# A change to a kernel

A Trainium2 kernel in raw Bass. Each change is traced through the code before it is run; then its result is given, and at the end why.

## The inputs

From the reference program:

~~~python
D_MODEL = 1024
BATCH = 1
SEQ = 512
DEPTH = 1
D_RNN = 1280
N_RNN_BLOCKS = 10
RNN_BLOCK = D_RNN // N_RNN_BLOCKS
RNN_CONV_WIDTH = 4
LRU_C = 8.0
N_HEADS = 8
HEAD_DIM = 128
D_ATTN = N_HEADS * HEAD_DIM
Q_BLOCK = 128
D_FF = 3 * D_MODEL
FFN_CONV_WIDTH = 3
RMS_EPS = 1e-6
SPLIT_SIZES = (D_RNN, D_RNN, D_ATTN, D_ATTN, D_ATTN, N_HEADS, 2 * D_MODEL)
D_IN = sum(SPLIT_SIZES)
N_MOD = 6
kernel_name = "hybrid_rglru_fox_convffn_adaln"
_drawn_inputs = setup_inputs
def setup_inputs(seed: int = 0) -> dict:
    key = jax.random.key(seed)
    ks = iter(jax.random.split(key, 40))
    nrm = lambda shape, s: jax.random.normal(next(ks), shape, jnp.float32) * s
    L = DEPTH
    a0 = jax.random.uniform(next(ks), (L, D_RNN), jnp.float32, 0.9, 0.999)
    return {
        "x": nrm((BATCH, SEQ, D_MODEL), 1.0),
        "c": nrm((BATCH, D_MODEL), 1.0),
        "w_ada": nrm((L, D_MODEL, N_MOD * D_MODEL), D_MODEL ** -0.5),
        "b_ada": nrm((L, N_MOD * D_MODEL), 0.01),
        "g_norm1": 1.0 + nrm((L, D_MODEL), 0.02),
        "w_in": nrm((L, D_MODEL, D_IN), D_MODEL ** -0.5),
        "w_rnn_conv": nrm((L, RNN_CONV_WIDTH, D_RNN), RNN_CONV_WIDTH ** -0.5),
        "b_rnn_conv": nrm((L, D_RNN), 0.01),
        "w_lru_a": nrm((L, N_RNN_BLOCKS, RNN_BLOCK, RNN_BLOCK), RNN_BLOCK ** -0.5),
        "b_lru_a": nrm((L, D_RNN), 0.01),
        "w_lru_i": nrm((L, N_RNN_BLOCKS, RNN_BLOCK, RNN_BLOCK), RNN_BLOCK ** -0.5),
        "b_lru_i": nrm((L, D_RNN), 0.01),
        "lru_lambda": jnp.log(a0) - jnp.log1p(-a0),
        "b_fgate": 3.0 + nrm((L, N_HEADS), 0.1),
        "w_proj_rnn": nrm((L, D_RNN, D_MODEL), D_RNN ** -0.5),
        "w_proj_attn": nrm((L, D_ATTN, D_MODEL), D_ATTN ** -0.5),
        "w_out": nrm((L, D_MODEL, D_MODEL), D_MODEL ** -0.5),
        "g_norm2": 1.0 + nrm((L, D_MODEL), 0.02),
        "w_ffn_up": nrm((L, D_MODEL, 2 * D_FF), D_MODEL ** -0.5),
        "w_ffn_conv": nrm((L, FFN_CONV_WIDTH, D_FF), FFN_CONV_WIDTH ** -0.5),
        "b_ffn_conv": nrm((L, D_FF), 0.01),
        "w_ffn_down": nrm((L, D_FF, D_MODEL), D_FF ** -0.5),
        "w_ada_final": nrm((D_MODEL, 2 * D_MODEL), D_MODEL ** -0.5),
        "b_ada_final": nrm((2 * D_MODEL,), 0.01),
        "g_final": 1.0 + nrm((D_MODEL,), 0.02),
    }
def setup_inputs(seed=0):
    import zlib
    import numpy as np
    out = dict(_drawn_inputs(seed))
    spreads = {}
    factors = {'b_ada': 3.691,
     'g_norm1': 5.088,
     'b_rnn_conv': 8.0,
     'b_lru_a': 35.389,
     'b_lru_i': 31.582,
     'b_fgate': 64.0,
     'g_norm2': 4.952,
     'b_ffn_conv': 37.322,
     'b_ada_final': 5.46,
     'g_final': 9.714}
    for name, (base, spread) in spreads.items():
        noise = np.random.default_rng([zlib.crc32(name.encode()), seed]).standard_normal(out[name].shape)
        drawn = base * np.exp(spread * noise) if base else spread * noise
        out[name] = __import__('jax').numpy.asarray(drawn.astype(out[name].dtype))
    for name, factor in factors.items():
        out[name] = (out[name] * factor).astype(out[name].dtype)
    return out
~~~

## The kernel

This version passes the check below. Parts that the changes do not touch are left out, as marked.

~~~python
import concourse.bass as bass
from concourse import mybir
from contextlib import ExitStack
FP32 = mybir.dt.float32
F32R = mybir.dt.float32r
BF16 = mybir.dt.bfloat16
ACT = mybir.ActivationFunctionType
ALU = mybir.AluOpType
AX_X = mybir.AxisListType.X
ds = bass.ds
P = 128
T = 512
NB = T // P
D = 1024
KD = D // P
DR = 1280
NR = DR // P
H = 8
# ... lines 19 to 23 left out
RING = 2
ARENA_KB = 206
COL_XR, COL_GR = 0, DR
COL_Q = 2 * DR
COL_K, COL_V = COL_Q + D, COL_Q + 2 * D
COL_FL = COL_Q + 3 * D
COL_MR = COL_FL + H
COL_MA = COL_MR + D
C_RNN = 0
C_MIX = C_RNN + NR
C_ATT = C_MIX + 2 * KD
C_PRA = C_ATT + 4 * H // 2
# ... lines 36 to 53 left out
def hybrid_block(nc, x, c, w_ada, b_ada, g_norm1, w_in, w_rnn_conv, b_rnn_conv, w_lru_a, b_lru_a,
# ... lines 55 to 58 left out
    with ctx:
# ... lines 60 to 64 left out
        def at(name, kb, shape, dtype=FP32):
            return nc.alloc_sbuf_tensor_at(name, shape, dtype, offset=base + int(kb * KB))
        HI, LO = 0, 1
        h = at("h", 0, [P, 2, KD, T], F32R)
        wsplit = at("wsplit", 32, [P, RING, 2, 2048], F32R)
        wraw = at("wraw", 64, [P, RING, 2048])
        yrnn = at("yrnn", 80, [P, 2, NR, T], F32R)
        qk = at("qk", 80, [P, 2, 2, 2, T], F32R)
# ... lines 73 to 81 left out
        ev = at("ev", 132, [P, 2, T])
# ... lines 83 to 98 left out
        merged_a = at("merged_a", 144, [P, KD, T])
# ... lines 100 to 105 left out
        vh = at("vh", 170, [P, 2, NB, 2 * P], F32R)
# ... lines 107 to 117 left out
        act_x = at("act_x", 144, [P, 4, 2, T], F32R)
        bc = at("bc", 178, [P, 3, D])
        g_rows = at("g_rows", 190, [P, D])
# ... lines 121 to 128 stand in the diff
        ones = at("ones", 200.5, [P, P])
        identb = at("identb", 201, [P, P], BF16)
        maskb = at("maskb", 201.25, [P, P], BF16)
# ... lines 132 to 140 stand in the diff
        cact, csig, ccol = cols(0, KD), cols(8, KD), cols(152, KD)
        gs1 = cols(16, KD)
# ... lines 143 to 146 left out
        lam_a, lam_e, lam_t, lam_u, lam_p = (cols(56 + NR * j, NR) for j in range(5))
# ... lines 148 to 155 left out
        ps = ctx.enter_context(nc.psum_tensor("ps", [P, 8, T], FP32))
        nF_dram = nc.dram_tensor("nF_dram", [H, T], FP32).ap()
        w_in_v = w_in[0].rearrange("(k p) n -> p k n", p=P)
        w_ada_v = w_ada[0].rearrange("(k p) n -> p k n", p=P)
        w_adf_v = w_ada_final.rearrange("(k p) n -> p k n", p=P)
        w_pr_v = w_proj_rnn[0].rearrange("(k p) n -> p k n", p=P)
# ... lines 162 to 171 left out
        small_loaded = sem("small_loaded")
        x_loaded = [sem(f"x_loaded{b}") for b in range(NB)]
        w_loaded = [sem(f"w_loaded{s}") for s in range(RING)]
# ... lines 175 to 183 left out
        nF_stored = sem("nF_stored")
# ... lines 185 to 189 left out
        w_hi = sem("w_hi")
        w_lo = sem("w_lo")
        w_used = sem("w_used")
        tile0 = sem("tile0")
        newton_step = sem("newton_step")
        consts = sem("consts")
# ... lines 196 to 218 left out
        fw_hi = sem("fw_hi")
        fw_lo = sem("fw_lo")
        fl_mm = sem("fl_mm")
        fl_step = sem("fl_step")
        fl_act = sem("fl_act")
        nFq_mm = sem("nFq_mm")
# ... lines 225 to 236 left out
        q_done = sem("q_done")
        sqrt_done = sem("sqrt_done")
# ... lines 239 to 241 left out
        y_part = sem("y_part")
        sigr_done = sem("sigr_done")
        mixa_done = sem("mixa_done")
        siga_done = sem("siga_done")
        att_hi = sem("att_hi")
        att_lo = sem("att_lo")
# ... lines 248 to 300 left out
        def landed(c0, i=0, stride=2):
            return 16 * (c0 // 2 + 1) + 8 * stride * i
        def whole(c0, i=0, stride=2):
            return c0 + RING + 1 + stride * i
        def first(c0, i=0, stride=2):
            return c0 + 1 - (2 * KD if c0 >= C_ATT - 4 else 0) - (2 if c0 >= C_UP else 0) + stride * i
# ... lines 307 to 312 stand in the diff
        P_AT = [0, P, 3 * P, 6 * P]
        PT_EVAC = [(5, 0, 4 * P, 0), (6, 0, 4 * P, 4 * P), (4, 2 * P, 2 * P, 8 * P)]
        PT_AT = {0: (5, 0, 0), 1: (6, 0, 4 * P), 3: (6, 3 * P, 7 * P), 2: (4, 2 * P, 8 * P)}
        SCALE = float(P) ** -0.5
# ... lines 317 to 326 left out
        def _(sp):
            def load(c0, i, src, k, n, stride=2):
                s = c0 % 2
                sp.wait_ge(w_lo, c0 + 1 + stride * i)
                sp.dma_start(wraw[:, s, 0:k * n].rearrange("p (k n) -> p k n", k=k), src)\
                  .then_inc(w_loaded[s], 16)
# ... lines 333 to 339 left out
            def cols_of(v, col, n):
                return v[:, :, ds(col, n)]
# ... lines 342 to 355 left out
            def rows(a, r0, src, n):
                sp.dma_start(vrows[r0:r0 + n, a], src).then_inc(vec_loaded, 16)
# ... lines 358 to 367 left out
            load_half(wraw[:, 1], COL_GR, 0, wh_loaded[1])
            load_half(wraw[:, 0], COL_XR + 256, 0, wh_loaded[0])
            for n in range(4, 8):
                load_first(n)
            load_half(wraw_r0, COL_XR, 1, wr0_loaded[1])
# ... lines 373 to 379 stand in the diff
            sp.wait_ge(ada_mm, 2)
            load_lru(ds(0, 2))
            load(C_RNN + 1, 1, cols_of(w_in_v, COL_GR + 256, 256), KD, 256)
            sp.wait_ge(lru_lo, 2)
            load_lru(ds(2, 2))
            with sp.Fori(2, NR // 2) as i:
                load(C_RNN, i, cols_of(w_in_v, COL_XR + 256 * i, 256), KD, 256)
                load(C_RNN + 1, i, cols_of(w_in_v, COL_GR + 256 * i, 256), KD, 256)
                sp.wait_ge(lru_lo, 1 + i)
# ... lines 389 to 397 stand in the diff
            def load_nF(i4):
# ... lines 399 to 415 stand in the diff
                sp.wait_ge(s_add, 2 * i4)
                load_nF(i4)
            for i in range(1, H // 2):
                load_step(4 * i)
                if i < H // 2 - 1:
                    load_ada2(2 * i + 4)
            load(C_PRA - 1, 0, cols_of(w_in_v, COL_MA + 768, 256), KD, 256)
# ... lines 423 to 426 left out
            sp.wait_ge(pv_mm, H)
# ... lines 428 to 430 left out
            sp.wait_ge(w_used, whole(C_PRA + 3))
            sp.dma_start(x1_nat[:, :, :], x_v).then_inc(xr_loaded, 16)
# ... lines 433 to 477 left out
        def _(ae):
            def hi(c0, i=0, n=2048, stride=2):
                s = c0 % 2
                ae.wait_ge(w_loaded[s], landed(c0, i, stride))
                ae.wait_ge(w_used, c0 + 1 + stride * i)
                ae.activation(wsplit[:, s, HI, 0:n], wraw[:, s, 0:n], ACT.Copy).then_inc(w_hi, 1)
# ... lines 484 to 565 left out
            def gelus(i):
                if i > 1:
                    ae.wait_ge(y_part, 4 * i - 4)
                for t in range(2):
                    if t == 0:
                        ae.wait_ge(tile0, first(C_RNN + 1, i))
                    else:
                        ae.wait_ge(w_used, whole(C_RNN + 1, i))
# ... lines 574 to 582 left out
            def gates_sqrt(i):
                for t in range(2):
                    ae.wait_ge(q_done, 2 * i + t + 1)
                    ae.activation(ev[:, t], ev[:, t], ACT.Sqrt).then_inc(sqrt_done, 1)
            ae.wait_ge(h_lo, KD)
# ... lines 588 to 596 stand in the diff
            conv_first(1, 1)
            hi(C_RNN + 2, 1)
# ... lines 599 to 604 left out
            for i in range(2, NR // 2):
                gelus(i - 1)
                hi(C_RNN + 1, i)
# ... lines 608 to 610 left out
                gates_exp(i - 1, 0)
                gates_exp(i - 1, 1)
# ... lines 613 to 645 stand in the diff
                    ae.wait_ge(w_used, whole(c0, i, 4))
                ae.activation(qk[:, t, which, HI], ps[:, t, :], ACT.Copy,
                              scale=SCALE if which == 0 else 1.0).then_inc(att_hi, 1)
            def v_hi(i, half):
                if half == 0:
                    ae.wait_ge(tile0, first(C_ATT + 2, i, 4))
                else:
# ... lines 653 to 658 stand in the diff
                else:
                    ae.wait_ge(w_used, whole(C_ATT - 1, i, 4))
                ae.activation(sig_a[:, 2 * (i - 1) + t], ps[:, t, :], ACT.Sigmoid).then_inc(siga_done, 1)
# ... lines 662 to 667 left out
            def probs_hi(i, t):
                for g, (bank, a, n, to) in enumerate(PT_EVAC):
                    ae.wait_ge(t_mm, 6 * (i - 1) + 3 * t + g + 1)
                    ae.activation(pt[:, HI, to:to + n], ps[:, bank, a:a + n], ACT.Copy).then_inc(pt_hi, 1)
            def y_hi(i, t):
                ae.wait_ge(pv_mm, 2 * (i - 1) + t + 1)
                ae.activation(yatt[:, HI, 2 * (i - 1) + t], ps[:, 7, :], ACT.Copy).then_inc(ya_hi, 1)
            def att_step(i):
# ... lines 676 to 686 left out
                hi(C_ATT + 2, i, stride=4)
                y_hi(i, 1)
                qk_hi(i, 0, 1)
                qk_hi(i, 1, 1)
                hi(C_ATT + 3, i, stride=4)
# ... lines 692 to 705 stand in the diff
            hi(C_PRA)
            exps(last, 0)
# ... lines 708 to 711 left out
            hi(C_PRA + 1)
# ... lines 713 to 817 left out
        def _(ve):
            F = FP32
            def lo(c0, i=0, n=2048, stride=2):
                s = c0 % 2
                ve.wait_ge(w_hi, c0 + 1 + stride * i)
                ve.tensor_tensor(wsplit[:, s, LO, 0:n], wraw[:, s, 0:n],
                                 wsplit[:, s, HI, 0:n].bitcast(F), ALU.subtract).then_inc(w_lo, 1)
# ... lines 825 to 881 left out
            def ada2(idx, k0, k1):
                ada_some(idx, k0, k1, ada2_raw, ada2_acc)
            def ada2_halves(idx):
                ada_halves(idx, ada2_acc, ada2_split)
# ... lines 886 to 931 left out
            def lam_do(ins):
                nonlocal lam_n
                ins.then_inc(lam_step, 1)
                lam_n += 1
                ve.wait_ge(lam_step, lam_n)
            def lam_times(d):
                lam_do(ve.tensor_tensor(lam_p, lam_p, lam_u, ALU.mult))
                lam_do(ve.tensor_scalar(lam_p, lam_p, 2.0 / d, None, ALU.add))
            def lam_first():
                ve.wait_ge(lam_exp, 1)
                lam_do(ve.tensor_scalar(lam_t, lam_e, 2.0, None, ALU.add))
                lam_do(ve.reciprocal(lam_t, lam_t))
                lam_do(ve.tensor_tensor(lam_t, lam_t, lam_e, ALU.mult))
                lam_do(ve.tensor_tensor(lam_u, lam_t, lam_t, ALU.mult))
# ... lines 946 to 954 stand in the diff
                lam_do(ve.tensor_scalar(sp_m8, lam_p, -LRU_C, None, ALU.mult))
                lam_do(ve.tensor_scalar(sp_p4, lam_p, LRU_C / 2, None, ALU.mult))
                assert lam_n == LAM_STEPS
            def lo_half(n, split, raw, half):
                ve.wait_ge(w_hi if half else wh_hi, n + 1)
                sl = slice(1024 * half, 1024 * half + 1024)
                ve.tensor_tensor(split[:, LO, sl], raw[:, sl], split[:, HI, sl].bitcast(F),
                                 ALU.subtract).then_inc(w_lo if half else wh_lo, 1)
            def h_low(k):
                ve.wait_ge(h_hi, k + 1)
                ve.tensor_tensor(h[:, LO, k], htmp[:, k % 2], h[:, HI, k].bitcast(F), ALU.subtract).then_inc(h_lo, 1)
# ... lines 966 to 975 left out
            lo_half(1, wsplit[:, 1], wraw[:, 1], 0)
# ... lines 977 to 980 left out
            ada_first_sums(1, 0, range(4, KD))
            lo_half(2, wsplit[:, 0], wraw[:, 0], 0)
# ... lines 983 to 989 stand in the diff
            h_low(6)
            h_low(7)
            lo_half(2, wsplit[:, 0], wraw[:, 0], 1)
            def conv(i, t):
                ve.wait_ge(conv0, 2 * i + t + 1)
                xt = xc[i % 2][:, t]
                for d in range(1, 4):
# ... lines 997 to 999 left out
                    ve.scalar_tensor_tensor(xt[:, d:T], ps[:, t if i else 4 + t, 0:T - d], vec[:, col:col + 1],
                                            xt[:, d:T], ALU.mult, ALU.add).then_inc(conv_tap, 1)
# ... lines 1002 to 1032 left out
            def recur(i, t):
# ... lines 1034 to 1036 left out
                ve.tensor_tensor(i_[:, t], ev[:, t], i_[:, t], ALU.mult).then_inc(u_done, 1)
# ... lines 1038 to 1040 left out
            def y_split(i, t):
# ... lines 1042 to 1046 left out
                ve.tensor_copy(yrnn[:, HI, 2 * i + t], g_[:, t]).then_inc(y_part, 1)
                ve.wait_ge(y_part, 4 * i + 2 * t + 1)
                ve.tensor_tensor(yrnn[:, LO, 2 * i + t], g_[:, t], yrnn[:, HI, 2 * i + t].bitcast(F),
                                 ALU.subtract).then_inc(y_part, 1)
            lru_low(0)
            conv(0, 0)
# ... lines 1053 to 1061 stand in the diff
            conv(1, 1)
            lru_low(1)
            xr_split(1, 0)
            xr_split(1, 1)
            lo(C_RNN + 2, 1)
# ... lines 1067 to 1072 left out
            for i in range(2, NR // 2):
# ... lines 1074 to 1084 left out
                if i == NR // 2 - 1:
                    lo(C_MIX + 1, 0, KD * P)
                y_split(i - 1, 0)
                y_split(i - 1, 1)
# ... lines 1089 to 1133 stand in the diff
                  .then_inc(att_lo, 1)
            def v_lo(i, half):
                ve.wait_ge(att_hi, 5 + half + 6 * i)
                sl = slice(2 * half, 2 * half + 2)
# ... lines 1138 to 1143 stand in the diff
                for turn, qb in enumerate(S_ORDER):
                    n = P * (qb + 1)
                    bank, a = S_AT[qb]
                    pr = prob[:, t, P_AT[qb]:P_AT[qb] + n]
                    ve.wait_ge(s_mm, 8 * (i - 1) + 4 * t + S_READY[turn])
                    ve.scalar_tensor_tensor(pr, ps[:, bank, a:a + n], nFq[:, qb, ds(2 * (i - 1) + t, 1)],
                                            nFb[:, t, 0:n], ALU.subtract, ALU.add).then_inc(s_add, 1)
# ... lines 1151 to 1168 left out
            def att_step(i, sums=True):
# ... lines 1170 to 1200 left out
                v_lo(i, 0)
                if sums:
                    ada2(b, 3, 8)
                    ada2_halves(b)
# ... lines 1205 to 1226 stand in the diff
            last = H // 2
            scores_add(last, 0)
            lo(C_PRA)
# ... lines 1230 to 1237 left out
            def gate_out(half):
                ve.wait_ge(w_loaded[half], landed(C_OUT + half))
                w = wraw[:, half].rearrange("p (k n) -> p k n", k=4)
                row = g1row[:, T * half:T * half + T].rearrange("p (a n) -> p a n", a=1)
                ve.tensor_tensor(w, w, row.broadcast_to([P, 4, T]), ALU.mult).then_inc(o_gated, 1)
# ... lines 1243 to 1420 left out
        def _(te):
            def mm3(dst, lhs, rhs, start, stop):
                te.matmul(dst, lhs(LO), rhs(HI), start=start, stop=False)
                te.matmul(dst, lhs(HI), rhs(LO), start=False, stop=False)
                return te.matmul(dst, lhs(HI), rhs(HI), start=False, stop=stop)
            def w_tile(s, k, t, n):
                return lambda part: wsplit[:, s, part, k * n + P * t:k * n + P * t + P]
            def features(x_, k):
                return lambda part: x_[:, part, k]
            def project(c0, x_, bank, t, n=256, kk=KD, ready=None):
                for k in range(kk):
                    if ready:
                        ready(k)
                    ins = mm3(ps[:, bank, :], w_tile(c0 % 2, k, t, n), features(x_, k), k == 0, k == kk - 1)
                return ins
            def project2(split, x_, bank, k0, k1, ready):
                for k in range(k0, k1):
                    ready(k)
                    for t in range(2):
                        ins = mm3(ps[:, bank + t, :],
# ... lines 1441 to 1458 left out
            def ada_first_total(g, v):
                te.wait_ge(ada_part, ada_summed(g, v) + len(ADA_DVE[g, v]))
                for j in range(4):
                    at_ = 4 * g + j
                    ins = te.matmul(ps[:, 7 - v, at_:at_ + 1], (ada_acc, ada_acc2)[v][:, P * j:P * j + P], ones[:, 0:1],
                                    start=False, stop=True, skip_group_check=True)
                ins.then_inc(ada_mm, 1)
            def keep_clock(n, bank=0):
                for _ in range(n):
                    te.matmul(ps[:, bank, 0:P], ones[:, :], ident[:, :], start=True, stop=True)
# ... lines 1469 to 1475 left out
            def x_transposes(b):
# ... lines 1477 to 1479 left out
                for half in range(2):
                    for j in range(4):
                        k = 4 * half + j
                        ins = te.transpose(ps[:, 2 + 2 * (b % 2) + half, P * j:P * j + P],
                                           x_nat[:, b, P * k:P * k + P], ident[:, :])
                    ins.then_inc(xT_mm, 1)
# ... lines 1486 to 1490 left out
            keep_clock(3, 1)
            x_transposes(2)
# ... lines 1493 to 1498 stand in the diff
            te.transpose(ps[:, 0, V_ROWS_A:V_ROWS_B], vrows[0:nb_, 1], ident[0:nb_, 0:nb_])
            te.transpose(ps[:, 0, V_ROWS_B:V_END], vrows[0:nc_, 2], ident[0:nc_, 0:nc_]).then_inc(vec_mm, 1)
# ... lines 1501 to 1503 left out
            keep_clock(8, 1)
            te.wait_ge(vec_ok, 2)
            te.wait_ge(xT_copied, 2 * NB)
            def rnn_gates(i):
                te.wait_ge(lru_lo, 2 + i)
                wait_from(te, sig_done, 4 * i)
                for t in range(2):
                    te.wait_ge(xr_part, 4 * i + 2 * t + 2)
                    for g in range(2):
                        mm3(ps[:, 4 + 2 * g + t, :], lambda part: lru_w[:, part, g, t],
                            lambda part: xrs[:, t, part], True, True).then_inc(gate_mm, 1)
# ... lines 1515 to 1542 left out
            te.wait_ge(w_lo, whole(C_RNN + 1, 1))
            te.wait_ge(gelu_done, 2)
            project(C_RNN + 1, h, 2, 0).then_inc(tile0, 1)
            project(C_RNN + 1, h, 3, 1).then_inc(w_used, 1)
# ... lines 1547 to 1549 left out
            def gate_mr(c0, bank, i=0):
                te.wait_ge(w_lo, whole(c0, i))
                project(c0, h, bank, 0, P).then_inc(w_used, 1)
            def proj_rnn(c0, bank, i=0, y_ready=None):
                te.wait_ge(w_lo, whole(c0, i))
                project(c0, yrnn, bank, 0, P, NR, y_ready).then_inc(w_used, 1)
            te.wait_ge(conv_tap, 3 * NR)
# ... lines 1557 to 1583 stand in the diff
            def v_proj(i):
                te.wait_ge(w_lo, whole(C_ATT + 2, i, 4))
                s = C_ATT % 2
                for b in range(NB):
                    if b % 2 == 0:
                        te.wait_ge(att_lo, 3 + b // 2 + 6 * i)
                    for k in range(KD):
                        ins = mm3(ps[:, b // 2, 256 * (b % 2):256 * (b % 2) + 256],
                                  lambda part: h[:, part, k, P * b:P * b + P],
                                  lambda part: wsplit[:, s, part, 256 * k:256 * k + 256], k == 0, k == KD - 1)
# ... lines 1594 to 1599 stand in the diff
                te.wait_ge(att_lo, 6 * (i - 1) + 5 + t)
                project(C_ATT - 1, h, t, t).then_inc(tile0 if t == 0 else w_used, 1)
# ... lines 1602 to 1609 stand in the diff
                    mm3(ps[:, bank, a:a + n], lambda part: qk[:, t, 0, part, P * qb:P * qb + P],
                        lambda part: qk[:, t, 1, part, 0:n], True, False)
                    te.matmul(ps[:, bank, a + n - P:a + n], identb[:, :], maskb[:, :], start=False, stop=True)\
                      .then_inc(s_mm, 1)
            def prob_transposes(i, t):
                te.wait_ge(p_norm, 8 * (i - 1) + 4 * t + 4)
                for kbs in ((0,), (1, 3), (2,)):
                    if kbs == (2,) and t == 0:
                        te.wait_ge(s_add, 8 * (i - 1) + 8)
                    for kb in kbs:
                        bank, a, _ = PT_AT[kb]
                        for qb in range(kb, NB):
                            at_ = a + P * (qb - kb)
                            pcol = P_AT[qb] + P * kb
                            ins = te.transpose(ps[:, bank, at_:at_ + P], prob[:, t, pcol:pcol + P], ident[:, :])
                    ins.then_inc(t_mm, 1)
            def weighted(i, t):
# ... lines 1627 to 1631 left out
                for kb in range(NB):
                    n = T - P * kb
                    a = PT_AT[kb][2]
                    ins = mm3(ps[:, 7, P * kb:T], lambda part: vh[:, part, kb, P * t:P * t + P],
                              lambda part: pt[:, part, a:a + n], kb == 0, kb == NB - 1)
                ins.then_inc(pv_mm, 1)
            def att_step(i, sums=True):
# ... lines 1639 to 1651 left out
                te.wait_ge(att_lo, 6 * i + 1)
                qk_proj(i, 1, 0)
                te.wait_ge(att_lo, 6 * i + 2)
                qk_proj(i, 1, 1)
                if sums:
                    te.wait_ge(ya_lo, 2 * i)
# ... lines 1658 to 1672 stand in the diff
            last = H // 2
            scores(last, 0)
# ... lines 1675 to 1677 left out
            def pra_first(k0, k1, t):
                for k in range(k0, k1):
                    te.wait_ge(ya_lo, k + 1)
                    ins = mm3(ps[:, t, :], w_tile(C_PRA % 2, k, t, 256), features(yatt, k), k == 0, k == KD - 1)
                return ins
            te.wait_ge(w_lo, whole(C_PRA))
# ... lines 1684 to 1704 left out
            def out_chunk(half):
                te.wait_ge(w_lo, whole(C_OUT + half))
                for b in (2, 3, 0, 1):
                    if b < 2:
                        te.wait_ge(mb_mul, 2 * b + half + 5)
                    for k in range(4):
                        if b == 2 and half == 0:
                            te.wait_ge(mb_lo, k + 1)
                        ins = mm3(ps[:, 2 * b + half, :], lambda part: h[:, part, k, P * b:P * b + P],
                                  lambda part: wsplit[:, half, part, T * k:T * k + T], k == 0, False)
                ins.then_inc(w_used, 1)
            def out_block(b):
                for half in range(2):
                    te.wait_ge(ox_lo, half + 1)
                    for k in range(4, KD):
                        ins = mm3(ps[:, 2 * b + half, :], lambda part: h[:, part, k, P * b:P * b + P],
# ... lines 1721 to 1723 left out
            def xn_transposes(b):
                for half in range(2):
                    te.wait_ge(xn_done, 2 * b + half + 1)
                    for j in range(4):
                        k = 4 * half + j
                        ins = te.transpose(ps[:, 2 * b + half, P * j:P * j + P], xn[:, b % 2, P * k:P * k + P],
# ... lines 1730 to 1747 left out
            def up_half(c0, bank, t, a):
                for k in range(KD):
                    ins = mm3(ps[:, bank, a:a + 256], w_tile(c0 % 2, k, t, 256),
# ... lines 1751 to 1823 left out
~~~

## The check

Each version is built for the chip and then run in the instruction-level simulator with its race detector on. The run must end, and the outputs must be finite and agree with the reference within bounds. A version can fail by a data race, a semaphore race, a deadlock, NaN or inf, wrong values, a read of memory that it has not written, or a refusal by the build. The simulator fills memory that was never written with NaN and refuses most reads of bytes that still belong to an earlier tile. The race detector takes semaphore waits and drains, with what follows from them, as order. Queue order serves between TensorE's matmuls and transposes, except in the row-tile case below; on another engine it does not order a compute instruction's write after an earlier compute instruction's read, whatever the distance. It also counts as data races, when nothing orders them, two engines on one PSUM bank and 32-partition quadrant, reads included; two matmuls from different row tiles of one tiling mode into one bank and quadrant; and two Pool instructions in which different Q7 cores both read or both write the same 16 partitions, the cores being counted from each operand's start partition. A wait on an engine's compute instruction covers its earlier compute instructions. Most reads of SBUF or PSUM bytes last written under another tensor's name are refused, padding included.

## Change 1, to the kernel above

~~~diff
--- before.py
+++ after.py
@@ -121,8 +121,6 @@
         o_nat = at("o_nat", 80, [P, NB, D])
         x2 = at("x2", 96, [P, NB, D])
         nF = at("nF", 192, [H, T])
-        fl1 = at("fl1", 194, [H, T])
-        fl2 = at("fl2", 196, [H, T])
         onesrow = at("onesrow", 198, [H, T])
         vrows = at("vrows", 192, [P, 3, P])
         ident = at("ident", 200, [P, P])
@@ -132,9 +130,11 @@
         vec = at("vec", 201.5, [P, V_END])
         mod = at("mod", 203, [P, 5 * KD])
         fw = at("fw", 203.25, [P, KD, H])
-        fws = at("fws", 203.5, [P, 2, KD, H], F32R)
+        vw = [at("vw_hi", 160, [P, KD, 256 + H], F32R), at("vw_lo", 178, [P, KD, 256 + H], F32R)]
+        fl1 = at("fl1", 203.5, [P, NB, H])
+        fl2 = at("fl2", 203.75, [P, NB, H])
         nFq = at("nFq", 204, [P, NB, H])
-        bfg = at("bfg", 204.125, [H, 1])
+        bfg = at("bfg", 204.125, [P, H])
         small = at("small", 204.25, [P, 160])
         def cols(a, n):
             return small[:, a:a + n]
@@ -307,6 +307,7 @@
         def wait_from(eng, s, value):
             if not isinstance(value, int) or value > 0:
                 eng.wait_ge(s, value)
+        V_BANKS = (slice(0, 4, 3), slice(1, 3))
         S_AT = [(2, 0), (4, 0), (2, P), (3, 0)]
         S_ORDER = (0, 2, 3, 1)
         S_READY = (2, 2, 3, 4)
@@ -373,7 +374,8 @@
             load_half(wraw[:, 1], COL_GR, 1, w_loaded[1])
             load_half(wraw[:, 0], COL_XR + 256, 1, w_loaded[0])
             sp.dma_start(fw[:, :, :], w_in_v[:, :, COL_FL:COL_FL + H]).then_inc(small_loaded, 16)
-            sp.dma_start(bfg[:, :], b_fgate[0].rearrange("(h a) -> h a", a=1)).then_inc(small_loaded, 16)
+            sp.dma_start(bfg[:, :], b_fgate[0].rearrange("(a h) -> a h", a=1).broadcast_to([P, H]))\
+              .then_inc(small_loaded, 16)
             def load_lru(blocks):
                 sp.dma_start(lru_raw[:, 0], w_la_v[:, blocks, :]).then_inc(lru_loaded, 16)
                 sp.dma_start(lru_raw[:, 1], w_li_v[:, blocks, :]).then_inc(lru_loaded, 16)
@@ -389,9 +391,11 @@
                 load_lru(ds(2 * i, 2))
             load(C_MIX, 0, cols_of(w_in_v, COL_MR, P), KD, P)
             load(C_MIX + 1, 0, cols_of(w_in_v, COL_MR + P, P), KD, P)
-            with sp.Fori(0, KD - 2) as j:
-                load(C_MIX + 2, j, cols_of(w_pr_v, P * j, P), NR, P)
-                load(C_MIX + 3, j, cols_of(w_in_v, COL_MR + 2 * P + P * j, P), KD, P)
+            load(C_MIX + 2, 0, cols_of(w_in_v, COL_MR + 2 * P, P), KD, P)
+            with sp.Fori(0, KD - 3) as j:
+                load(C_MIX + 3, j, cols_of(w_pr_v, P * j, P), NR, P)
+                load(C_MIX + 4, j, cols_of(w_in_v, COL_MR + 3 * P + P * j, P), KD, P)
+            load(C_MIX + 13, 0, cols_of(w_pr_v, 5 * P, P), NR, P)
             load(C_MIX + 14, 0, cols_of(w_pr_v, 6 * P, P), NR, P)
             load(C_MIX + 15, 0, cols_of(w_pr_v, 7 * P, P), NR, P)
             load_ada2(4)
@@ -399,17 +403,18 @@
                 row = nF_dram.rearrange("(a h) t -> a (h t)", a=1)[:, ds(i4 * (T // 2), 2 * T)]
                 sp.dma_start(nFb[:, :, :].rearrange("p h t -> p (h t)"), row.broadcast_to([P, 2 * T]))\
                   .then_inc(nF_loaded, 16)
-            load(C_ATT, 0, cols_of(w_in_v, COL_Q, 256), KD, 256)
-            load(C_ATT + 1, 0, cols_of(w_in_v, COL_K, 256), KD, 256)
-            load(C_ATT + 2, 0, cols_of(w_in_v, COL_V, 256), KD, 256)
-            sp.wait_ge(fl_step, 6)
-            sp.dma_start(nF_dram, nF[:, :]).then_inc(nF_stored, 16)
-            sp.wait_ge(nF_stored, 16)
-            load_nF(0)
+            load(C_ATT, 0, cols_of(w_in_v, COL_V, 256), KD, 256)
+            load(C_ATT + 1, 0, cols_of(w_in_v, COL_Q, 256), KD, 256)
+            load(C_ATT + 2, 0, cols_of(w_in_v, COL_K, 256), KD, 256)
             sp.dma_start(g1row[:, :], b_ada[:, 2 * D:3 * D].broadcast_to([P, D])).then_inc(g1_loaded, 16)
             def load_step(i4):
                 load(C_ATT - 1, i4, cols_of(w_in_v, COL_MA - 256 + 64 * i4, 256), KD, 256, 1)
                 load_ada2(i4 // 2 + 3)
+                if i4 == 4:
+                    sp.wait_ge(fl_step, 7)
+                    sp.dma_start(nF_dram, nF[:, :]).then_inc(nF_stored, 16)
+                    sp.wait_ge(nF_stored, 16)
+                    load_nF(0)
                 load(C_ATT, i4, cols_of(w_in_v, COL_Q + 64 * i4, 256), KD, 256, 1)
                 load(C_ATT + 1, i4, cols_of(w_in_v, COL_K + 64 * i4, 256), KD, 256, 1)
                 load(C_ATT + 2, i4, cols_of(w_in_v, COL_V + 64 * i4, 256), KD, 256, 1)
@@ -588,9 +593,6 @@
             lru_high(0)
             conv_first(0, 0)
             conv_first(0, 1)
-            ae.wait_ge(small_loaded, 32)
-            ae.activation(fws[:, HI].rearrange("p k h -> p (k h)"),
-                          fw[:, :, :].rearrange("p k h -> p (k h)"), ACT.Copy).then_inc(fw_hi, 1)
             gelus(0)
             hi(C_RNN + 1, 1)
             conv_first(1, 0)
@@ -613,33 +615,39 @@
                 conv_first(i, 1)
                 hi(C_RNN + 2, i)
                 gates_sqrt(i - 1)
-            def branch_gate(j, c0, i=0):
+            def branch_gate(j, c0, bank=0, i=0):
                 ae.wait_ge(w_used, whole(c0, i))
-                ae.activation(merged_a[:, j], ps[:, 0 if c0 != C_MIX + 1 else 1, :], ACT.Sigmoid)\
-                  .then_inc(sigr_done, 1)
+                ae.activation(merged_a[:, j], ps[:, bank, :], ACT.Sigmoid).then_inc(sigr_done, 1)
             i = NR // 2 - 1
             hi(C_MIX + 1, 0, KD * P)
             gelus(i)
             sigmoids(i)
             gates_exp(i, 0)
+            hi(C_MIX + 2, 0, KD * P)
             gates_exp(i, 1)
-            hi(C_MIX + 2, 0, NR * P)
-            gates_sqrt(i)
+            ae.wait_ge(q_done, 2 * i + 1)
+            ae.activation(ev[:, 0], ev[:, 0], ACT.Sqrt).then_inc(sqrt_done, 1)
+            hi(C_MIX + 3, 0, NR * P)
+            ae.wait_ge(q_done, 2 * i + 2)
+            ae.activation(ev[:, 1], ev[:, 1], ACT.Sqrt).then_inc(sqrt_done, 1)
             ae.wait_ge(ix_done, NR)
             branch_gate(0, C_MIX)
-            branch_gate(1, C_MIX + 1)
-            with ae.Fori(0, KD - 2) as j:
-                hi(C_MIX + 3, j, KD * P)
-                hi(C_MIX + 4, j, NR * P)
-                branch_gate(j + 2, C_MIX + 3, j)
+            branch_gate(1, C_MIX + 1, 1)
+            branch_gate(2, C_MIX + 2, 3)
+            with ae.Fori(0, KD - 3) as j:
+                hi(C_MIX + 4, j, KD * P)
+                hi(C_MIX + 5, j, NR * P)
+                branch_gate(j + 3, C_MIX + 4, 0, j)
+            hi(C_MIX + 14, 0, NR * P)
             hi(C_MIX + 15, 0, NR * P)
-            ae.wait_ge(fl_step, 2)
-            ae.activation(fl2[:, :], fl2[:, :], ACT.Exp).then_inc(fl_act, 1)
-            ae.wait_ge(fl_step, 3)
-            ae.activation(fl2[:, :], fl2[:, :], ACT.Ln).then_inc(fl_act, 1)
-            hi(C_ATT)
+            ae.wait_ge(w_loaded[C_ATT % 2], landed(C_ATT))
+            ae.wait_ge(w_used, C_ATT + 1)
+            ae.activation(vw[HI][:, :, 0:256], wraw[:, C_ATT % 2].rearrange("p (k n) -> p k n", k=KD), ACT.Copy)\
+              .then_inc(w_hi, 1)
+            ae.wait_ge(small_loaded, 32)
+            ae.activation(vw[HI][:, :, 256:256 + H], fw[:, :, :], ACT.Copy).then_inc(fw_hi, 1)
             def qk_hi(i, t, which):
-                c0 = C_ATT + which
+                c0 = C_ATT + which + (1 if isinstance(i, int) and i == 0 else 0)
                 if t == 0:
                     ae.wait_ge(tile0, first(c0, i, 4))
                 else:
@@ -653,6 +661,13 @@
                     ae.wait_ge(w_used, whole(C_ATT + 2, i, 4))
                 ae.activation(vh[:, HI, 2 * half:2 * half + 2].rearrange("p b d -> p (b d)"),
                               ps[:, half, :], ACT.Copy).then_inc(att_hi, 1)
+            def v_first_hi(half):
+                if half == 0:
+                    ae.wait_ge(tile0, first(C_ATT))
+                else:
+                    ae.wait_ge(w_used, whole(C_ATT))
+                ae.activation(vh[:, HI, 2 * half:2 * half + 2], ps[:, V_BANKS[half], 0:256], ACT.Copy)\
+                  .then_inc(att_hi, 1)
             def gate_a(i, t):
                 if t == 0:
                     ae.wait_ge(tile0, first(C_ATT - 1, i, 4))
@@ -692,14 +707,18 @@
                 v_hi(i, 0)
                 v_hi(i, 1)
             hi(C_ATT + 1)
+            v_first_hi(0)
+            v_first_hi(1)
+            ae.wait_ge(fl_step, 3)
+            ae.activation(fl2[:, :, :], fl2[:, :, :], ACT.Exp).then_inc(fl_act, 1)
+            ae.wait_ge(fl_step, 4)
+            ae.activation(fl2[:, :, :], fl2[:, :, :], ACT.Ln).then_inc(fl_act, 1)
+            hi(C_ATT + 2)
             qk_hi(0, 0, 0)
             qk_hi(0, 1, 0)
-            hi(C_ATT + 2)
+            hi(C_ATT + 3)
             qk_hi(0, 0, 1)
             qk_hi(0, 1, 1)
-            hi(C_ATT + 3)
-            v_hi(0, 0)
-            v_hi(0, 1)
             with ae.Fori(1, H // 2) as i:
                 att_step(i)
             last = H // 2
@@ -946,9 +965,11 @@
                 lam_do(ve.tensor_scalar(lam_p, lam_u, 2.0 / 17, 2.0 / 15, ALU.mult, ALU.add))
                 for d in (13, 11, 9):
                     lam_times(d)
+            def lam_next():
+                for d in (7, 5, 3):
+                    lam_times(d)
             def lam_rest():
-                for d in (7, 5, 3, 1):
-                    lam_times(d)
+                lam_times(1)
                 lam_do(ve.tensor_tensor(lam_p, lam_p, lam_t, ALU.mult))
                 lam_do(ve.tensor_scalar(lam_u, lam, -1.0, 0.0, ALU.mult, ALU.max))
                 lam_do(ve.tensor_tensor(lam_p, lam_p, lam_u, ALU.add))
@@ -983,7 +1004,7 @@
             ada_first_sums(1, 1)
             lo_half(0, wsplit_r0, wraw_r0, 1)
             ada_first_store(1, lam_first)
-            lam_rest()
+            lam_next()
             h_low(4)
             h_low(5)
             lo_half(1, wsplit[:, 1], wraw[:, 1], 1)
@@ -1053,9 +1074,7 @@
             xr_split(0, 0)
             conv(0, 1)
             xr_split(0, 1)
-            ve.wait_ge(fw_hi, 1)
-            ve.tensor_tensor(fws[:, LO].rearrange("p k h -> p (k h)"), fw[:, :, :].rearrange("p k h -> p (k h)"),
-                             fws[:, HI].rearrange("p k h -> p (k h)").bitcast(F), ALU.subtract).then_inc(fw_lo, 1)
+            lam_rest()
             ve.wait_ge(h_tmp, KD)
             lo(C_RNN + 1, 1)
             conv(1, 0)
@@ -1089,45 +1108,34 @@
             i = NR // 2 - 1
             gated_input(i)
             decay(i, (0,))
-            lo(C_MIX + 2, 0, NR * P)
+            lo(C_MIX + 2, 0, KD * P)
             decay(i, (1,))
             recur(i, 0)
+            lo(C_MIX + 3, 0, NR * P)
             recur(i, 1)
             y_split(i, 0)
             y_split(i, 1)
-            def gate_product(j, c0, i=0):
+            def gate_product(j, c0, bank=2, i=0):
                 ve.wait_ge(sigr_done, j + 1)
                 ve.wait_ge(w_used, whole(c0, i))
-                ve.tensor_tensor(merged_a[:, j], ps[:, 2 if c0 != C_MIX + 15 else 1, :], merged_a[:, j], ALU.mult)\
-                  .then_inc(mixa_done, 1)
-            with ve.Fori(0, KD - 2) as j:
-                lo(C_MIX + 3, j, KD * P)
-                gate_product(j, C_MIX + 2, j)
-                lo(C_MIX + 4, j, NR * P)
+                ve.tensor_tensor(merged_a[:, j], ps[:, bank, :], merged_a[:, j], ALU.mult).then_inc(mixa_done, 1)
+            with ve.Fori(0, KD - 3) as j:
+                lo(C_MIX + 4, j, KD * P)
+                gate_product(j, C_MIX + 3, 2, j)
+                lo(C_MIX + 5, j, NR * P)
+            lo(C_MIX + 14, 0, NR * P)
+            gate_product(KD - 3, C_MIX + 13)
             lo(C_MIX + 15, 0, NR * P)
-            ve.wait_ge(fl_mm, 1)
-            ve.wait_ge(small_loaded, 32)
-            ve.wait_ge(consts, 7)
-            ve.tensor_scalar(fl1[:, :], ps[0:H, 3, :], bfg[:, 0:1], None, ALU.add).then_inc(fl_step, 1)
-            ve.wait_ge(fl_step, 1)
-            ve.scalar_tensor_tensor(fl2[:, :], fl1[:, :], -1.0, fl1[:, :], ALU.mult, ALU.min).then_inc(fl_step, 1)
-            ve.wait_ge(fl_act, 1)
-            ve.tensor_scalar(fl2[:, :], fl2[:, :], 1.0, None, ALU.add).then_inc(fl_step, 1)
-            ve.tensor_scalar(fl1[:, :], fl1[:, :], 0.0, None, ALU.min).then_inc(fl_step, 1)
-            ve.wait_ge(fl_act, 2)
-            ve.wait_ge(fl_step, 4)
-            ve.tensor_tensor(fl1[:, :], fl2[:, :], fl1[:, :], ALU.subtract).then_inc(fl_step, 1)
-            ve.wait_ge(fl_step, 5)
-            ve.tensor_tensor_scan(nF[:, :], onesrow[:, :], fl1[:, :], 0.0, ALU.mult, ALU.add)\
-              .then_inc(fl_step, 1)
             gate_product(KD - 2, C_MIX + 14)
-            lo(C_ATT)
-            gate_product(KD - 1, C_MIX + 15)
-            ve.wait_ge(nFq_mm, 1)
-            ve.tensor_copy(nFq[:, :, :].rearrange("p b h -> p (b h)"), ps[:, 3, 0:NB * H]).then_inc(fl_step, 1)
-            ve.wait_ge(fl_step, 7)
+            ve.wait_ge(w_hi, C_ATT + 1)
+            ve.tensor_tensor(vw[LO][:, :, 0:256], wraw[:, C_ATT % 2].rearrange("p (k n) -> p k n", k=KD),
+                             vw[HI][:, :, 0:256].bitcast(F), ALU.subtract).then_inc(w_lo, 1)
+            ve.wait_ge(fw_hi, 1)
+            ve.tensor_tensor(vw[LO][:, :, 256:256 + H], fw[:, :, :], vw[HI][:, :, 256:256 + H].bitcast(F),
+                             ALU.subtract).then_inc(fw_lo, 1)
+            gate_product(KD - 1, C_MIX + 15, 1)
             def qk_lo(i, t, which):
-                n0 = 1 + 2 * which + t
+                n0 = 1 + 2 * which + t + (2 if isinstance(i, int) and i == 0 else 0)
                 ve.wait_ge(att_hi, n0 + 6 * i)
                 ve.scalar_tensor_tensor(qk[:, t, which, LO], ps[:, t, :], SCALE if which == 0 else 1.0,
                                         qk[:, t, which, HI].bitcast(F), ALU.mult, ALU.subtract)\
@@ -1138,6 +1146,16 @@
                 ve.tensor_tensor(vh[:, LO, sl].rearrange("p b d -> p (b d)"), ps[:, half, :],
                                  vh[:, HI, sl].rearrange("p b d -> p (b d)").bitcast(F), ALU.subtract)\
                   .then_inc(att_lo, 1)
+            def v_first_lo(half):
+                two = slice(2 * half, 2 * half + 2)
+                ve.wait_ge(att_hi, 1 + half)
+                ve.tensor_tensor(vh[:, LO, two], ps[:, V_BANKS[half], 0:256], vh[:, HI, two].bitcast(F), ALU.subtract)\
+                  .then_inc(att_lo, 1)
+                if half == 0:
+                    ve.wait_ge(small_loaded, 32)
+                ve.tensor_tensor(fl1[:, two], ps[:, V_BANKS[half], 256:256 + H],
+                                 bfg[:, :].rearrange("p (a h) -> p a h", a=1).broadcast_to([P, 2, H]), ALU.add)\
+                  .then_inc(fl_step, 1)
             def scores_add(i, t):
                 if t == 0:
                     ve.wait_ge(nF_loaded, 16 * i)
@@ -1205,22 +1223,38 @@
                 v_lo(i, 1)
             lo(C_ATT + 1)
             ada2(4, 0, 4)
+            v_first_lo(0)
+            ada2(4, 4, 7)
+            v_first_lo(1)
+            ve.wait_ge(fl_step, 2)
+            ve.scalar_tensor_tensor(fl2[:, :, :], fl1[:, :, :], -1.0, fl1[:, :, :], ALU.mult, ALU.min)\
+              .then_inc(fl_step, 1)
+            ada2(4, 7, 8)
+            ve.wait_ge(fl_act, 1)
+            ve.tensor_scalar(fl2[:, :, :], fl2[:, :, :], 1.0, None, ALU.add).then_inc(fl_step, 1)
+            ve.tensor_scalar(fl1[:, :, :], fl1[:, :, :], 0.0, None, ALU.min).then_inc(fl_step, 1)
+            ada2_halves(4)
+            ve.wait_ge(fl_act, 2)
+            ve.wait_ge(fl_step, 5)
+            ve.tensor_tensor(fl1[:, :, :], fl2[:, :, :], fl1[:, :, :], ALU.subtract).then_inc(fl_step, 1)
+            lo(C_ATT + 2)
             qk_lo(0, 0, 0)
+            ada2(5, 0, 3)
             qk_lo(0, 1, 0)
-            lo(C_ATT + 2)
-            ada2(4, 4, 7)
+            ve.wait_ge(fl_mm, 1)
+            ve.wait_ge(consts, 7)
+            ve.tensor_tensor_scan(nF[:, :], onesrow[:, :], ps[0:H, 3, :], 0.0, ALU.mult, ALU.add)\
+              .then_inc(fl_step, 1)
+            lo(C_ATT + 3)
             qk_lo(0, 0, 1)
-            ada2(4, 7, 8)
-            ada2_halves(4)
-            ada2(5, 0, 3)
-            qk_lo(0, 1, 1)
-            lo(C_ATT + 3)
+            ve.wait_ge(nFq_mm, 1)
+            ve.tensor_copy(nFq[:, :, :].rearrange("p b h -> p (b h)"), ps[:, 2, 0:NB * H]).then_inc(fl_step, 1)
+            ve.wait_ge(fl_step, 8)
+            ada2(5, 3, 8)
             ve.wait_ge(g1_loaded, 16)
             gate1_store(4, 0)
-            v_lo(0, 0)
-            ada2(5, 3, 8)
             ada2_halves(5)
-            v_lo(0, 1)
+            qk_lo(0, 1, 1)
             with ve.Fori(1, H // 2 - 1) as i:
                 att_step(i)
             att_step(H // 2 - 1, sums=False)
@@ -1493,6 +1527,7 @@
             ada_piece(0, 1, 0, begin=True)
             x_transposes(3)
             ada_first_total(0, 0)
+            keep_clock(6, 1)
             te.wait_ge(vec_loaded, 16 * 7)
             nb_, nc_ = V_ROWS_B - V_ROWS_A, V_END - V_ROWS_B
             te.wait_ge(vec_ok, 1)
@@ -1557,27 +1592,23 @@
             gate_mr(C_MIX, 0)
             gate_mr(C_MIX + 1, 1)
             te.wait_ge(gelu_done, NR)
-            te.wait_ge(fw_lo, 1)
-            for k in range(KD):
-                ins = mm3(ps[0:H, 3, :], lambda part: fws[:, part, k], features(h, k), k == 0, k == KD - 1)
-            ins.then_inc(fl_mm, 1)
-            proj_rnn(C_MIX + 2, 2, 0, lambda k: te.wait_ge(y_part, 2 * k + 2))
-            te.wait_ge(sigr_done, 2)
-            gate_mr(C_MIX + 3, 0)
-            with te.Fori(1, KD - 2) as j:
+            gate_mr(C_MIX + 2, 3)
+            proj_rnn(C_MIX + 3, 2, 0, lambda k: te.wait_ge(y_part, 2 * k + 2))
+            te.wait_ge(sigr_done, 1)
+            gate_mr(C_MIX + 4, 0)
+            with te.Fori(1, KD - 3) as j:
                 te.wait_ge(mixa_done, j)
-                proj_rnn(C_MIX + 2, 2, j)
-                te.wait_ge(sigr_done, j + 2)
-                gate_mr(C_MIX + 3, 0, j)
+                proj_rnn(C_MIX + 3, 2, j)
+                te.wait_ge(sigr_done, j + 3)
+                gate_mr(C_MIX + 4, 0, j)
+            te.wait_ge(mixa_done, KD - 3)
+            proj_rnn(C_MIX + 13, 2)
             te.wait_ge(mixa_done, KD - 2)
             proj_rnn(C_MIX + 14, 2)
+            te.wait_ge(sigr_done, 2)
             proj_rnn(C_MIX + 15, 1)
-            te.wait_ge(fl_step, 6)
-            for b in range(NB):
-                ins = te.transpose(ps[:, 3, H * b:H * b + H], nF[:, P * b:P * b + P], ident[0:H, 0:H])
-            ins.then_inc(nFq_mm, 1)
             def qk_proj(i, which, t):
-                c0 = C_ATT + which
+                c0 = C_ATT + which + (1 if isinstance(i, int) and i == 0 else 0)
                 if t == 0:
                     te.wait_ge(w_lo, whole(c0, i, 4))
                 project(c0, h, t, t).then_inc(tile0 if t == 0 else w_used, 1)
@@ -1594,6 +1625,18 @@
                     if b == 1:
                         ins.then_inc(tile0, 1)
                 ins.then_inc(w_used, 1)
+            def v_first():
+                te.wait_ge(w_lo, whole(C_ATT))
+                te.wait_ge(fw_lo, 1)
+                for b in range(NB):
+                    if b == 2:
+                        te.wait_ge(mixa_done, KD)
+                    for k in range(KD):
+                        ins = mm3(ps[:, (0, 3, 1, 2)[b], 0:256 + H], lambda part: h[:, part, k, P * b:P * b + P],
+                                  lambda part: vw[part][:, k], k == 0, k == KD - 1)
+                    if b == 1:
+                        ins.then_inc(tile0, 1)
+                ins.then_inc(w_used, 1)
             def gate_proj(i, t):
                 if t == 0:
                     te.wait_ge(w_lo, whole(C_ATT - 1, i, 4))
@@ -1602,8 +1645,9 @@
             def scores(i, t):
                 te.wait_ge(att_lo, 6 * (i - 1) + 4)
                 if t == 1:
+                    te.wait_ge(att_lo, 6 * i)
                     te.wait_ge(s_add, 8 * (i - 1) + 4)
-                te.wait_ge(fl_step, 7)
+                te.wait_ge(fl_step, 8)
                 for qb in S_ORDER:
                     n = P * (qb + 1)
                     bank, a = S_AT[qb]
@@ -1658,15 +1702,26 @@
                     ada_total(2 * i + 4, 7, ada2_split)
                 v_proj(i)
             te.wait_ge(sigr_done, KD)
+            v_first()
+            te.wait_ge(att_lo, 1)
+            te.wait_ge(fl_step, 1)
             qk_proj(0, 0, 0)
-            te.wait_ge(mixa_done, KD)
             qk_proj(0, 0, 1)
-            te.wait_ge(att_lo, 1)
+            te.wait_ge(att_lo, 2)
+            te.wait_ge(fl_step, 6)
+            for b in range(NB):
+                ins = te.transpose(ps[0:H, 3, P * b:P * b + P], fl1[:, b], ident[:, :])
+            ins.then_inc(fl_mm, 1)
+            te.wait_ge(att_lo, 3)
             qk_proj(0, 1, 0)
-            te.wait_ge(att_lo, 2)
+            te.wait_ge(fl_step, 7)
+            for b in range(NB):
+                ins = te.transpose(ps[:, 2, H * b:H * b + H], nF[:, P * b:P * b + P], ident[0:H, 0:H])
+            ins.then_inc(nFq_mm, 1)
+            te.wait_ge(att_lo, 4)
             qk_proj(0, 1, 1)
             ada_total(4, 7, ada2_split)
-            v_proj(0)
+            te.wait_ge(att_lo, 5)
             with te.Fori(1, H // 2 - 1) as i:
                 att_step(i)
             att_step(H // 2 - 1, sums=False)
~~~

### Trace

1. The hunks, in the diff's order.
 - Tensors: `fl1`, `fl2` become [P, NB, H] at 203.5 and 203.75. `fws` goes. `vw` is a pair of [P, KD, 264] at 160 and 178. `bfg` becomes [P, H].
 - `V_BANKS`: banks (0,3) and (1,2).
 - SP: broadcast load of `bfg`; mix chunks in the order gate0, gate1, gate2, proj0, gate3, ...; attention chunks in the order V, Q, K; the nF round trip moves into `load_step(4)`.
 - ACT: the `fws` split goes; mix order; V split into `vw`; `v_first_hi`; Exp/Ln on `fl2`.
 - DVE: `lam_next`/`lam_rest`; mix order; V and fw low parts; `v_first_lo`; the fl chain with `fl_step` up to 8.
 - PE: six extra `keep_clock` matmuls in bank 1; mix order with gate2 in bank 3; `v_first` in banks 0,3,1,2; transposes into banks 3 and 2; new waits.

2. Space. One `vw` tensor is 8·264·4 = 8448 B, so 160–168.25 and 178–186.25. `merged_a` ends at 160 and `vh` covers 170–178, so neither touches. `fw` is 256 B and ends at 203.5; `fl1` and `fl2` are 128 B each and end at 203.625 and 203.875; `bfg` is 32 B and ends below `small`. The other tenants of 160–168 and 178–186 are in left-out lines and are not judged.

3. Mix chunk numbers. C_MIX = 10, C_ATT = 26. Projection j sits at +3+2j for j = 0..4, gate j+3 at +4+2j, then projections 5, 6, 7 at +13, +14, +15. SP loads `COL_MR + 3 * P + P * j` at C_MIX+4+2j: gate 3+j. Widths on ACT and DVE: KD*P for +2 and +4+2j, NR*P for +3, +5+2j (up to +13), +14, +15. All agree.

4. Can the mix loop hang? `hi(+14)` needs chunk +12 used; PE issues it in trip j = 4 after `sigr_done` 7, met by gate 6 from ACT's trip j = 3. PE's +13 needs `mixa_done` 5, met by product 4 in DVE's last trip, before `lo(+14)`. +14 needs 6, met by `gate_product(KD - 3, C_MIX + 13)`. At the head, ACT runs `hi(+2)` between the two exps and DVE runs `lo(+2)` between the two decays; `hi(+3)` follows sqrt 0, and `lo(+3)` follows `recur(i, 0)`. No cycle.

5. Mix banks. Gate2 goes to bank 3 after `gelu_done` NR. Bank 0 is rewritten after `sigr_done` 1, then j+3, which is the sigmoid of gate j+2, the preceding occupant. Bank 2 follows `mixa_done` j, then 5, then 6. Bank 1 takes projection 7 after `sigr_done` 2. These close. `merged_a[:, 2]` is now written after `ix_done` and chunk +2, earlier than before; what shares 148–150 is left out.

6. V split. ACT waits `w_used` 27, so chunk 24 is used. Its increment gives `w_hi` 27, the value DVE waits for; DVE's gives `w_lo` 29 = whole(C_ATT). SP reloads slot 0 with K after `w_lo` 29, so both reads of raw V are over. K's `hi(C_ATT + 2)` waits `w_used` 29. `v_first` also waits `fw_lo` 1, which covers columns 256–263, so all of `vw` is written before it is read.

7. `v_first` entry. Blocks 0..3 go to banks 0, 3, 1, 2. Banks 0 and 3 are free by `sigr_done` KD; banks 1 and 2 by `te.wait_ge(mixa_done, KD)` at b == 2. Each output is 264 fp32, inside one bank. `slice(0, 4, 3)` selects 0 and 3, `slice(1, 3)` selects 1 and 2: half 0 is blocks 0,1 and half 1 is blocks 2,3. The mapping holds.

8. Counts. `att_hi`: V 1,2; Q 3,4; K 5,6. `qk_lo` at i = 0 waits 3+2·which+t, giving 3,4,5,6. `att_lo` follows the same order. `fl_step`: 1,2 from `v_first_lo`, 3 min, 4 and 5, 6 subtract, 7 scan, 8 nFq. SP waits 7 before storing nF, and `scores` waits 8. Both fit.

9. Who frees each V bank before the Q projection writes there? PE runs:
 `v_first()`, `te.wait_ge(att_lo, 1)`, `te.wait_ge(fl_step, 1)`, `qk_proj(0, 0, 0)`, `qk_proj(0, 0, 1)`, and only then `te.wait_ge(att_lo, 2)`.
 For bank 0: `att_lo` 1 is `v_first_lo(0)`, which itself waited `att_hi` 1, and `fl_step` 1 is the read of columns 256–263. Bank 0 closes.

10. For bank 1: `qk_proj(i, which, t)` calls `project(c0, h, t, t)`, so `qk_proj(0, 0, 1)` writes `ps[:, 1, :]`. Bank 1 holds V block 2 from `v_first`. Its readers are `v_first_hi(1)` on ACT and, on DVE, both instructions of `v_first_lo(1)` (columns 0:256 and 256:264), through `V_BANKS[1]`.

11. Could another wait cover it? At t == 0 the only inner wait is `te.wait_ge(w_lo, whole(C_ATT + 1))` = 30, from `lo(C_ATT + 1)`. On DVE that precedes `ada2(4, 0, 4)`, `v_first_lo(0)`, `ada2(4, 4, 7)` and `v_first_lo(1)`. At t == 1 `qk_proj` has no wait. `att_lo` 1 and `fl_step` 1 both come from half 0. On ACT, `v_first_hi(1)` increments `att_hi` to 2, and PE reaches that only through `att_lo` 2, after the write. The removed `mixa_done` KD wait guarded the earlier tenant of bank 1, and its move into `v_first` says nothing of the V readers. Nothing orders the write after the reads.

12. Is it only a possibility? The missing order is structural: PE writes bank 1 on all 128 partitions while ACT and DVE reads of the same bank and quadrants are unordered. The Trainium skill's PSUM page says that engines on one bank and quadrant at once collide even for different addresses, and that the hardware does not arbitrate. DVE also has `ada2(4, 4, 7)` to run before its reads, while PE needs only one tile of matmuls to reach bank 1, so V block 2 and its forget logits may be overwritten as well.

13. The rest of that block. Transposes into bank 3 follow `fl_step` 6 (all fl reads done, `fl1` final). Bank 0 is reused after `att_lo` 3, bank 2 after `fl_step` 7, bank 1 for K after `att_lo` 4. The scan reads `ps[0:H, 3, :]` after `fl_mm` 1, with one PSUM operand, which is legal for the Vector engine. DVE reaches the scan without needing K, and SP issues `load_ada2(5)` before its `fl_step` 7 wait, so no cycle shows.

14. Weighing. No printed line points to a build refusal or a deadlock. The one firm fault is bank 1: `qk_proj(0, 0, 1)` against `v_first_hi(1)` and `v_first_lo(1)`, unordered on every schedule. Wrong values could follow, but the race detector should meet the race first. The forecast is a data race on a PSUM bank.

Verdict before the run: it fails with a data race (chance of passing: 6 in 100).

### Result

The version failed with a data race.

~~~text
PsumBankConflict: PSUM bank conflict (core 0): PE WRITE(ps) and the earlier Activation READ(ps) both use PSUM bank 1, partitions 0-31, and nothing orders them: the earlier instruction is Activation instruction #156 and engine PE is only synchronized with Activation instructions through #155.
Prior Instruction I-840 : ACT Activation wait:S[w_used]>=29 out=[dt.float32r@vh_93_set+512:[[2048, 128], [1, 512]]] in=[dt.float32@ps_set+512:[[4096, 128], [512, 2], [1, 256]], 0, 1, 0] func=ActivationFunctionType.Copy  update:S[att_hi]++1
Current Instruction I-4188 :  PE Matmult out=[dt.float32@ps_set+512:[[4096, 128], [1, 512]]] in=[dt.float32r@h_49_set:[[8192, 128], [1, 512]], dt.float32r@wsplit_50_set+6272:[[8192, 128], [1, 128]]] start_tensor_calc=True stop_tensor_calc=False tile_size=(128, 128) tile_position=(0, 0) 
~~~

## Trying a fix

Steps 9 to 11 found this fault. Activation #156 is `v_first_hi(1)`, I-840, reading banks 1 and 2 and raising `att_hi`. PE's I-4188 is the first matmul of `qk_proj(0, 0, 1)`, writing bank 1. `att_lo` 1 covers Activation only through #155, `v_first_hi(0)`.

~~~diff
--- before.py
+++ after.py
@@ -1707,6 +1707,7 @@
             te.wait_ge(fl_step, 1)
             qk_proj(0, 0, 0)
+            te.wait_ge(att_lo, 2)
+            te.wait_ge(fl_step, 2)
             qk_proj(0, 0, 1)
-            te.wait_ge(att_lo, 2)
             te.wait_ge(fl_step, 6)
             for b in range(NB):
~~~

`att_lo` 2 follows `att_hi` 2, so it covers the Activation read, and `fl_step` 2 covers the forget-logit read of bank 1. Both come from `v_first_lo(1)`, which needs only `v_first` from PE, so no cycle arises. The waits add no increments. Other banks have their waits. The remaining risk is a fault hidden so far, likely in the left-out tenants around `vw` or in the later counts. Chance of passing: 82 in 100.

The patched version passed the check.

The run confirms that, with `att_lo` 2 and `fl_step` 2 waited for before `qk_proj(0, 0, 1)`, the check finds no fault; the patched version was not run on a chip. The patch cures the fault. Since `fl_step` 2 follows `att_lo` 2 on DVE, it would have served alone. Given up is the overlap of the second Q tile with half 1's reads. The risk that the forecast guessed in left-out tenants did not show.

## Why change 1 failed

The deciding rule, from the stated check and the Trainium skill's PSUM page, is that two engines on one bank and quadrant need an order, reads included.

Before the change, `te.wait_ge(mixa_done, KD)` stood directly before the second Q tile, and the V projection came last, each of its halves behind its own `att_lo` wait. Moving V to the front gave bank 1 new readers, and the old wait did not count them.

A chip is exposed too: colliding reads mostly return wrong data. Whether the two overlap in time there was not tried.

The trace in hindsight. Steps 9 to 11 decided it. The message names the ACT half of that pair; the DVE reads of bank 1 are unordered by the same lines but not named, since the run stopped first.

Step 13 is false in "DVE reaches the scan without needing K": K is chunk `C_ATT + 2`, and `lo(C_ATT + 2)` precedes the scan, so K's weights must be loaded and split; only K's projection is not needed. No cycle follows, since K's `hi` waits for `w_used` 29 and for K's load, which itself waits for `w_lo` 29; both are given before.

Steps 2 and 5 left the sharing of 160–168.25, 178–186.25 and 148–150 to unprinted lines. That is false in part: `bc` at 178, 12 KiB long, is printed and shares 178–186.25, and `act_x` at 144, 16 KiB long, is printed and shares 148–150. The patched version keeps those placements, so the simulator found no fault there.

To carry over. When an inserted stage fills several PSUM banks and is drained in halves, check for each following write which half read that exact bank, and that the waits before the write come, directly or through other waits, after that half's reads on every engine.
